# A change to a kernel

A Trainium2 kernel in Tile. Each change is traced through the code before it is run; then its result is given, and at the end why.

## The inputs

From the reference program:

~~~python
D_MODEL = 1024
BATCH = 1
SEQ = 1024
DEPTH = 1
DEC_BATCH = 8
DEC_SEQ = 1
PAST_LEN = 256
PAGE_SIZE = 128
N_HEADS = 8
KV_HEADS = 2
HEADS_PER_GROUP = N_HEADS // KV_HEADS
HEAD_DIM = 64
ROPE_DIM = HEAD_DIM // 4
ROPE_THETA = 500000.0
CMP_BLOCK = 32
CMP_STRIDE = 16
CMP_HIDDEN = 256
SEL_BLOCK = 64
N_SEL = 16
WINDOW = 512
Q_BLOCK = 128
FORCED_SCORE = 1e6
CONV_WIDTH = D_MODEL // 2
CONV_K = 3
ATTN_WIDTH = N_HEADS * HEAD_DIM
KV_WIDTH = KV_HEADS * HEAD_DIM
N_BRANCH = 2
SPLIT_SIZES = (ATTN_WIDTH, 6 * KV_WIDTH, 3 * N_HEADS, ATTN_WIDTH, 3 * CONV_WIDTH, CONV_WIDTH, N_BRANCH * D_MODEL)
IN_WIDTH = sum(SPLIT_SIZES)
RMS_EPS = 1e-6
kernel_name = "nsa_shortconv_gated_hybrid_step"
_drawn_inputs = setup_inputs
def setup_inputs(seed: int = 0) -> dict:
    key = jax.random.key(seed)
    ks = jax.random.split(key, 24)
    n_pages = PAST_LEN // PAGE_SIZE
    n_phys = (5 * DEC_BATCH * n_pages) // 4
    wbuf = min(WINDOW, PAST_LEN)
    f32 = jnp.float32
    def nrm(k, shape, s):
        return jax.random.normal(k, shape, f32) * s
    page_table = jax.random.permutation(ks[0], n_phys)[:DEC_BATCH * n_pages].reshape(DEC_BATCH, n_pages).astype(jnp.int32)
    return {
        "x_prompt": nrm(ks[1], (BATCH, SEQ, D_MODEL), 1.0),
        "x_sample": nrm(ks[2], (DEC_BATCH, DEC_SEQ, D_MODEL), 1.0),
        "cache_kv_pages": nrm(ks[3], (DEPTH, n_phys, PAGE_SIZE, 4, KV_HEADS, HEAD_DIM), 1.0),
        "state_win_kv": nrm(ks[4], (DEPTH, DEC_BATCH, wbuf, 2, KV_HEADS, HEAD_DIM), 1.0),
        "state_conv": nrm(ks[5], (DEPTH, DEC_BATCH, CONV_K - 1, CONV_WIDTH), 1.0),
        "page_table": page_table,
        "c_prompt": nrm(ks[6], (BATCH, D_MODEL), 1.0),
        "c_sample": nrm(ks[7], (DEC_BATCH, D_MODEL), 1.0),
        "w_ada": nrm(ks[8], (DEPTH, D_MODEL, 3 * D_MODEL), 0.5 * D_MODEL ** -0.5),
        "b_ada": nrm(ks[9], (DEPTH, 3 * D_MODEL), 0.01),
        "g_pre": 1.0 + nrm(ks[10], (DEPTH, D_MODEL), 0.02),
        "g_post": 1.0 + nrm(ks[11], (DEPTH, D_MODEL), 0.02),
        "w_in": nrm(ks[12], (DEPTH, D_MODEL, IN_WIDTH), D_MODEL ** -0.5),
        "pe_cmp": nrm(ks[13], (DEPTH, 2, CMP_BLOCK, HEAD_DIM), 0.02),
        "w_cmp1": nrm(ks[14], (DEPTH, 2, CMP_BLOCK * HEAD_DIM, CMP_HIDDEN), (CMP_BLOCK * HEAD_DIM) ** -0.5),
        "w_cmp2": nrm(ks[15], (DEPTH, 2, CMP_HIDDEN, HEAD_DIM), CMP_HIDDEN ** -0.5),
        "conv_w": nrm(ks[16], (DEPTH, CONV_K, CONV_WIDTH), CONV_K ** -0.5),
        "w_br_a": nrm(ks[17], (DEPTH, ATTN_WIDTH, D_MODEL), ATTN_WIDTH ** -0.5),
        "w_br_b": nrm(ks[18], (DEPTH, CONV_WIDTH, D_MODEL), CONV_WIDTH ** -0.5),
        "w_out": nrm(ks[19], (DEPTH, D_MODEL, D_MODEL), D_MODEL ** -0.5),
    }
def setup_inputs(seed=0):
    import zlib
    import numpy as np
    out = dict(_drawn_inputs(seed))
    spreads = {}
    factors = {'b_ada': 2.808, 'g_post': 8.0, 'pe_cmp': 8.0}
    for name, (base, spread) in spreads.items():
        noise = np.random.default_rng([zlib.crc32(name.encode()), seed]).standard_normal(out[name].shape)
        drawn = base * np.exp(spread * noise) if base else spread * noise
        out[name] = __import__('jax').numpy.asarray(drawn.astype(out[name].dtype))
    for name, factor in factors.items():
        out[name] = (out[name] * factor).astype(out[name].dtype)
    return out
~~~

## The kernel

This version passes the check below. Parts that the changes do not touch are left out, as marked.

~~~python
from contextlib import ExitStack
import numpy as np
import concourse.bass as bass
import concourse.tile as tile
from concourse import mybir
from concourse.masks import make_identity
import concourse._compat as _compat
def _quiet(msg, *args, **kwargs):
    pass
_compat.warn_once_per_call_stack = _quiet
bass.log.warn_once_per_call_stack = _quiet
F32 = mybir.dt.float32
# ... lines 13 to 15 left out
OP = mybir.AluOpType
AX = mybir.AxisListType
PSUM = bass.MemoryType.PSUM
D = 1024
T = 1024
NS = 8
TT = T + NS
CH = TT // 3
KT = D // 128
# ... lines 25 to 27 left out
EPS = 1.0e-6
def constants():
# ... lines 30 to 34 left out
    rope = np.stack([np.concatenate([co, co]), np.concatenate([-si, si])]).astype(np.float32)
# ... lines 36 to 59 left out
    return dict(k_rope=rope, k_big=big, k_smp=smsk.astype(np.float32), k_sel=sel)
def build(tc, I, O, stop=None, dbg=None):
# ... lines 62 to 65 left out
def _build(ctx, tc, nc, I, O, stop, dbg):
    def pool(name, side=None, ctx_=ctx, bufs=1):
        return ctx_.enter_context(tc.tile_pool(name=name, bufs=bufs, side=side, reuse_waits="tile"))
    def dma(out, in_):
        return nc.sync.dma_start(out, in_)
    V, A, P, PE = nc.vector, nc.scalar, nc.gpsimd, nc.tensor
# ... lines 72 to 74 left out
    def bank(tag):
        return psum.tile([128, 512], F32, name="ps" + tag, tag=tag, bufs=NB[tag])
    def f32(ap):
        return ap.bitcast(F32)
    def mm(out, lhsT, rhs, start, stop):
        PE.matmul(out, lhsT, rhs, start=start, stop=stop, skip_group_check=True)
    def copy(eng, out, in_):
        if eng is A:
            A.activation(out, in_, AF.Copy)
        else:
            eng.tensor_copy(out, in_)
    def sub(eng, out, a, b):
        eng.tensor_tensor(out=out, in0=a, in1=b, op=OP.subtract)
    ident = cst.tile([128, 128], F32, name="ident")
    make_identity(nc, ident)
    kbig = cst.tile([128, 768 + 120 + 1], F32, name="kbig")
    ksmp = cst.tile([64, 264], F32, name="ksmp")
    ksel = cst.tile([19, 153], F32, name="ksel")
    msk, cmsk, pmod = kbig[:, 0:768], kbig[:, 768:888], kbig[:, 888:889]
    prmT = cst.tile([128, 52], F32, name="prmT")
    cA = cst.tile([128, KT, 18], F32R, name="cA")
    cB = cst.tile([128, KT, 18], F32R, name="cB")
    mhalf = cst.tile([128, 1], F32, name="mhalf")
# ... lines 98 to 112 left out
    Hh = hp.tile([128, KT, TT], F32R, name="Hh")
    Hl = hp.tile([128, KT, TT], F32R, name="Hl")
    w_in = I["w_in"][0].rearrange("(k p) c -> p k c", p=128)
    class Weights:
# ... lines 117 to 121 left out
        def add(self, shape, srcs):
# ... lines 123 to 130 left out
        def load(self):
            if self.nl >= len(self.items) or self.nl >= self.nsp + 3:
                return
            shape, srcs = self.items[self.nl]
            t = wp.tile([128] + list(shape), F32, name="wraw", tag="wraw", bufs=3)
            for dst, src in srcs:
                dma(dst(t), src)
            self.raw[self.nl] = t
            self.nl += 1
        def do_split(self):
            n = self.nsp
            if n >= len(self.items) or n >= self.nr + 3:
                return
            self.load()
            shape, _ = self.items[n]
            r = self.raw.pop(n)
            h = wp.tile([128] + list(shape), F32R, name="wh", tag="wh", bufs=3)
            l = wp.tile([128] + list(shape), F32R, name="wl", tag="wl", bufs=3)
            copy(self.hi, h, r)
            sub(self.lo, l, r, h)
            self.split[n] = (h, l)
            self.nsp += 1
            self.load()
        def get(self):
            while self.nsp <= self.ng:
                self.do_split()
            r = self.split.pop(self.ng)
            self.ng += 1
            return r
        def release(self):
            self.nr += 1
            self.do_split()
    W = Weights()
    w1 = [I["w_cmp1"][0, i].rearrange("(k p) c -> p k c", p=128) for i in range(2)]
    def w1_items(kind):
        for j in range(8):
            W.add((2, 256), [(lambda t: t, w1[kind][:, 2 * j:2 * j + 2, :])])
    kvc = lambda k: [(KV0 + 128 * k, 128)]
    W.add_cols(kvc(0))
    W.add_cols(kvc(1))
    w1_items(0)
    W.add_cols(kvc(2))
    w1_items(1)
    for k in (3, 4, 5):
        W.add_cols(kvc(k))
    for j in range(4):
        W.add_cols([(Q0 + 64 * j, 64), (Q0 + 64 * (j + 4), 64)])
    def proj(evac, M=128):
        ws = [W.get(), W.get()]
        for c in range(3):
            acc = bank("acc")
            cs = slice(c * CH, (c + 1) * CH)
            for k in range(KT):
                wh, wl = ws[k // 4]
                o = acc[:M, :CH]
                mm(o, wh[:, k % 4, :], Hh[:, k, cs], k == 0, False)
                mm(o, wh[:, k % 4, :], Hl[:, k, cs], False, False)
                mm(o, wl[:, k % 4, :], Hh[:, k, cs], False, k == KT - 1)
                if c == 2 and k == 3:
                    W.release()
                if k < KT - 1:
                    yield (c, k)
            if c == 2:
                W.release()
            evac(c, acc[:M, :CH], cs)
            yield (c, KT - 1)
    def run(gen, hooks=None):
# ... lines 198 to 363 stand in the diff
    for j in range(2):
        src = I["page_table"]
        dma(pti[64 * j:64 * j + 64, :], bass.AP(tensor=src.tensor, offset=src.offset + j, ap=[[0, 64], [2, NS]]))
    copy(V, ptf, pti)
    V.tensor_scalar(ptf, ptf, 64.0, pmod, op0=OP.mult, op1=OP.add)
    for i, (mul, add) in enumerate(((4.0, 0.0), (4.0, 1.0), (2.0, 1.0))):
        for par in range(2):
            V.tensor_scalar(pif[:, i, :, par], ptf, 2.0 * mul, par * mul + add, op0=OP.mult, op1=OP.add)
    copy(V, idx, pif)
    cache = I["cache_kv_pages"][0]
    rows1 = cache.rearrange("n p k g d -> (n p k) (g d)")
    rows2 = cache.rearrange("n p (h k) g d -> (n p h) (k g d)", h=2)
    def gather(out, s, what):
        for par in range(2):
            nc.gpsimd.indirect_dma_start(
                out=out[:, par], out_offset=None, in_=rows2 if what == 2 else rows1,
                in_offset=bass.IndirectOffsetOnAxis(ap=idx[:, what, s, par:par + 1], axis=0))
# ... lines 381 to 401 stand in the diff
        pt = bank("T")
        for t in range(4):
            PE.transpose(pt[:, t * 128:(t + 1) * 128], raw[:, (t0 + t) * 128:(t0 + t + 1) * 128], ident)
        kvt = rp.tile([128, 4, 128], F32, name="kvt", tag="kvt", bufs=2)
        p4 = pt.rearrange("p (t c) -> p t c", t=4)
        if kind < 4 or hf == 1:
            copy(A, kvt, p4)
            if kind < 4:
                dst = O["kv_rows_prompt"][0, 0, t0 * 128:(t0 + 4) * 128, kind].rearrange(
                    "(t p) g d -> p t (g d)", p=128)
            else:
                dst = O["win_kv_prompt"][0, 0, :, kind - 4].rearrange("(t p) g d -> p t (g d)", p=128)
            dma(dst, kvt)
        if kind in (3, 5):
            v = VS[(kind - 3) // 2]
            pg = pt.rearrange("p (t g d) -> p t g d", t=4, g=2)
            hi = v[:, t0:t0 + 4, :, 0:64]
            copy(A, hi, pg)
            sub(V, v[:, t0:t0 + 4, :, 64:128], pg, hi)
    def sample_rows(kind):
        raw = raws[kind]
        pt = bank("T")
        PE.transpose(pt[:NS, 0:128], raw[:, T:TT], ident)
        copy(V, kvs[:, kind, :], pt[:NS, 0:128])
        if kind in (2, 4):
            copy(V, kn[:, kind // 2 - 1, :], raw[:, T:TT])
    def make_keys(kind):
        b = kind // 2 - 1
        raw = raws[kind]
        for g in range(2):
            r, o = slice(64 * g, 64 * g + 64), slice(64 - 64 * g, 128 - 64 * g)
            copy(A, KS[b][g][r, :], raw[r, 0:T])
            sub(V, KS[b][g][o, :], raw[r, 0:T], KS[b][g][r, :])
    NC = 386
    X = [xp.tile([128, 387, 8], F32R, name=f"X{i}") for i in range(2)]
    for t in X:
        V.memset(f32(t[:, 386]), 0.0)
    xf = xp.tile([128, 64, 8], F32, name="xf")
    w2r = xp.tile([128, 2, 2, 64], F32, name="w2r")
    w2h = xp.tile([128, 2, 2, 64], F32R, name="w2h")
    w2l = xp.tile([128, 2, 2, 64], F32R, name="w2l")
    hidp = {}
    G = {}
    def gathers(kind, s0, s1):
        for s in range(s0, s1):
            if s % 2 == 0:
                G[kind, s // 2] = xp.tile([128, 2, 2, 128], F32, name="G", tag="G", bufs=4)
            gather(G[kind, s // 2][:, s % 2], s, kind)
# ... lines 450 to 452 left out
    def x_sample(kind, s0):
        pt = bank("S")
        g2 = xp.tile([128, 2, 2, 128], F32, name="G2", tag="G2", bufs=1)
        for g in range(2):
            copy(A, g2[:, :, g, :].rearrange("p s (a d) -> p s a d", a=2),
                 G[kind, s0 // 2][:, :, :, 64 * g:64 * g + 64])
        for i in range(4):
            PE.transpose(pt[:, i * 128:(i + 1) * 128], g2[:, i // 2, i % 2, :], ident)
        split_x(slice(128 + 32 * s0, 128 + 32 * s0 + 64), pt.rearrange("p (c m) -> p c m", m=8))
    def x_prompt(kind, g):
        raw = raws[kind]
# ... lines 464 to 469 left out
    def compress1(kind):
        hidp[kind] = [bank("S"), bank("S")]
        for j in range(8):
            wh, wl = W.get()
            for jj in range(2):
                kt = 2 * j + jj
                c0, m = kt // 8, kt % 8
# ... lines 477 to 485 left out
    def compress_act(kind):
# ... lines 487 to 493 left out
        for hh in range(2):
# ... lines 495 to 501 left out
            V.tensor_scalar(y, ps[:, 0:NC], b[:, 0:1], 0.5, op0=OP.add, op1=OP.mult)
            V.scalar_tensor_tensor(y, t, 1.0, y, op0=OP.add, op1=OP.mult)
            copy(A, sh[:, hh, :], y)
            sub(V, sl[:, hh, :], y, sh[:, hh, :])
        sil[kind] = (sh, sl)
    def compress2(kind):
        sh, sl = sil[kind]
        ps = bank("T")
        for hh in range(2):
            wh, wl = (w[:, hh].rearrange("p a d -> p (a d)") for w in (w2h, w2l))
            mm(ps[:, 0:384], wh, sh[:, hh, 0:384], hh == 0, False)
            mm(ps[:, 0:384], wh, sl[:, hh, 0:384], False, False)
            mm(ps[:, 0:384], wl, sh[:, hh, 0:384], False, hh == 1)
        if kind == 0:
            for g in range(2):
                r, o = slice(64 * g, 64 * g + 64), slice(64 - 64 * g, 128 - 64 * g)
                src = ps[r, 64 * g:64 * g + 64]
                copy(V, kc[r, g, :], src)
                sub(V, kc[o, g, :], src, kc[r, g, :])
            copy(V, kcs, ps[:, 128:384])
        else:
            v = xp.tile([64, 2, 2, 64], F32, name="cv", tag="cv", bufs=1)
            for i in range(2):
                copy(V, v[:, :, i, :], ps[0:64, 0:128].rearrange("p (g c) -> p g c", g=2))
            vsm = xp.tile([128, 256], F32, name="cvs", tag="cvs", bufs=1)
            copy(A, vsm, ps[:, 128:384])
            pt = bank("T")
            for g in range(2):
                PE.transpose(pt[:, g * 64:g * 64 + 64], v[:, g].rearrange("p i c -> p (i c)"), ident[:64, :64])
            for i in range(2):
                PE.transpose(pt[:, 128 + i * 128:256 + i * 128], vsm[:, i * 128:(i + 1) * 128], ident)
            V.memset(f32(vc), 0.0)
            for g in range(2):
                src = pt[:, g * 64:g * 64 + 64]
                copy(V, vc[:, g, 0:64], src)
                sub(V, vc[0:64, g, 64:128], src[0:64], vc[0:64, g, 0:64])
            copy(V, vcs, pt[:, 128:384].rearrange("p (i c) -> p i c", i=2))
    def q_evac(j):
        def evac(c, acc, cs):
            A.activation(QO[:, j, cs], acc, AF.Copy, scale=-0.125)
            rope(QO[:, j, cs], c, cs)
# ... lines 543 to 556 stand in the diff
        x_prompt(1, 0)
        x_prompt(1, 1)
        x_pe(1)
    run(proj(kv_evac(2)), {(0, 1): lambda: h2(), (0, 2): lambda: compress2(0),
                           (0, 4): lambda: x_sample(1, 0), (1, 0): lambda: x_sample(1, 2),
                           (1, 4): lambda: x_sample(1, 4), (2, 0): lambda: x_sample(1, 6),
                           (2, 2): lambda: rows_out(1, 0), (2, 4): lambda: rows_out(1, 1),
                           (2, 6): lambda: sample_rows(1)})
    compress1(1)
    compress_act(1)
    make_keys(2)
    gen = proj(kv_evac(3))
# ... lines 569 to 575 stand in the diff
    def h4():
# ... lines 577 to 583 stand in the diff
    dma(gr, w_in[:, :, G0:G0 + 24])
    V.memset(f32(g56), 0.0)
    V.memset(f32(g24), 0.0)
    copy(V, g56[:, :, 0:24], gr)
    copy(V, g24[:, :, 0:24], gr)
    sub(V, g56[:, :, 32:56], gr, g56[:, :, 0:24])
    run(proj(q_evac(0)), {(0, 2): lambda: rows_out(5, 0), (0, 6): lambda: rows_out(5, 1),
                          (1, 0): lambda: sample_rows(5)})
    gz = gp.tile([56, TT], F32, name="gz")
    for c in range(3):
        acc = bank("acc")
        cs = slice(c * CH, (c + 1) * CH)
        for k in range(KT):
            mm(acc[:56, :CH], g56[:, k, :], Hh[:, k, cs], k == 0, False)
            mm(acc[:56, :CH], g24[:, k, :], Hl[:, k, cs], False, k == KT - 1)
        copy(A, gz[:, cs], acc[:56, :CH])
    def gates():
        pt = bank("T")
        for t in range(8):
            PE.transpose(pt[:, t * 56:(t + 1) * 56], gz[:, t * 128:(t + 1) * 128], ident[:56, :56])
        gt = gp.tile([128, 8, 56], F32, name="gt", tag="gt", bufs=1)
        copy(V, gt, pt[:, 0:448].rearrange("p (t c) -> p t c", t=8))
        V.tensor_tensor(out=gate, in0=gt[:, :, 0:24], in1=gt[:, :, 32:56], op=OP.add)
        A.activation(gate, gate, AF.Tanh, scale=0.5)
        V.tensor_scalar(gate, gate, 0.5, 0.5, op0=OP.mult, op1=OP.add)
        pt = bank("T")
        PE.transpose(pt[:NS, 0:56], gz[:, T:TT], ident[:56, :56])
        copy(V, gt[:NS, 0, :], pt[:NS, 0:56])
        V.tensor_tensor(out=gsm, in0=gt[:NS, 0, 0:24], in1=gt[:NS, 0, 32:56], op=OP.add)
        A.activation(gsm, gsm, AF.Tanh, scale=0.5)
        V.tensor_scalar(gsm, gsm, 0.5, 0.5, op0=OP.mult, op1=OP.add)
        for s in range(NS):
            dma(gsr[8 * s:8 * s + 8, :], gsm[s:s + 1, :].rearrange("o (h b) -> o h b", b=3))
        dma(O["kv_rows_sample"][0, :, 0].rearrange("s k g d -> s (k g d)"), kvs[:, 0:4, :].rearrange("s k c -> s (k c)"))
        dma(O["win_kv_sample"][0, :, 256].rearrange("s k g d -> s (k g d)"),
            kvs[:, 4:6, :].rearrange("s k c -> s (k c)"))
# ... lines 620 to 626 stand in the diff
    if stop == "q":
        att.close()
        return
    wba = I["w_br_a"][0].rearrange("(h j p) c -> h p j c", h=2, p=64)
    wbb = I["w_br_b"][0].rearrange("(k p) c -> p k c", p=128)
    wada = I["w_ada"][0].rearrange("(k p) c -> p k c", p=128)
    CONV = (CC0, CX0, CB0, CG0)
    for f in range(4):
        for c0 in CONV:
            W.add_cols([(c0 + 128 * f, 128)])
    for f in range(KT):
        W.add_cols([(GB0 + 128 * f, 128)])
        W.add((4, 128), [(lambda t: t, wbb[:, :, 128 * f:128 * f + 128])])
    for b in range(2):
        for k in range(KT):
            W.add((1, 512), [(lambda t: t, wada[:, k:k + 1, 2048 + 512 * b:2560 + 512 * b])])
    for j in range(4):
        W.add_cols([(ZA0 + 64 * j, 64), (ZA0 + 64 * (j + 4), 64)])
    for f in range(KT):
        W.add_cols([(GA0 + 128 * f, 128)])
# ... lines 647 to 655 stand in the diff
        u = sp.tile([128, TT + 2], F32, name="u", tag="u", bufs=1)
        wt = [prmT[:, 8 + 4 * j + f:9 + 4 * j + f] for j in range(3)]
        def e_cc(c, acc, cs):
            if c == 0:
                V.memset(u[:, 0:2], 0.0)
            copy(A, u[:, 2 + cs.start:2 + cs.stop], acc)
        def e_cx(c, acc, cs):
            us = u[:, 2 + cs.start:2 + cs.stop]
            V.tensor_tensor(out=us, in0=acc, in1=us, op=OP.mult)
            n = CH if c < 2 else CH - NS
            o = y[:, cs.start:cs.start + n]
            V.tensor_scalar(o, u[:, cs.start:cs.start + n], wt[0], None, op0=OP.mult)
            for j in (1, 2):
                V.scalar_tensor_tensor(o, u[:, cs.start + j:cs.start + j + n], wt[j], o, op0=OP.mult, op1=OP.add)
            if c == 2:
                o = y[:, T:TT]
                st = scT[:, f].rearrange("p (s j) -> p s j", j=2)
                V.tensor_scalar(o, st[:, :, 0], wt[0], None, op0=OP.mult)
                V.scalar_tensor_tensor(o, st[:, :, 1], wt[1], o, op0=OP.mult, op1=OP.add)
                V.scalar_tensor_tensor(o, u[:, T + 2:TT + 2], wt[2], o, op0=OP.mult, op1=OP.add)
                pt = bank("T")
                PE.transpose(pt[:10, 0:128], u[:, T:TT + 2], ident)
# ... lines 678 to 680 left out
        def e_cg(c, acc, cs):
            t = sp.tile([128, 512], F32, name="ct", tag="tmp", bufs=1)[:, 0:CH]
            A.activation(t, acc, AF.Tanh, scale=0.5)
            V.scalar_tensor_tensor(t, t, 1.0, acc, op0=OP.add, op1=OP.mult)
            V.scalar_tensor_tensor(y[:, cs], t, 0.5, y[:, cs], op0=OP.mult, op1=OP.mult)
        for e in (e_cc, e_cx, e_cb, e_cg):
            yield from proj(e)
# ... lines 688 to 707 left out
    WMAX = {0: 64, 1: 1024, 2: 640}
# ... lines 709 to 730 left out
    def a_steps(u):
        hh, lo = None, None
        u.P = ap.tile([128, 4, WMAX[u.br]], F32, name=f"P{u.br}", tag=f"P{u.br}", bufs=1)
        u.mx = ap.tile([128, 4, 2], F32, name="mx", tag="mx", bufs=3)
        u.sm = ap.tile([128, 8], F32, name="sm", tag="sm", bufs=3)
        if u.br == 0:
            K = kc[:, u.g, :]
        else:
            K = KS[u.br - 1][u.g]
        k0 = u.blocks[0] * 128
        r = slice(64 * u.g, 64 * u.g + 64)
        for j in range(4):
            hh, lo = QT[u.i]
            for ci, (o, n, m) in enumerate(u.ch):
# ... lines 745 to 750 left out
                if ci == len(u.ch) - 1:
                    A.activation(u.P[:, j, 0:u.n], u.P[:, j, 0:u.n], AF.Exp, bias=u.mx[:, j, ci:ci + 1], scale=-1.0,
                                 accum_out=u.sm[:, j:j + 1])
# ... lines 754 to 768 left out
    def b_steps(u):
# ... lines 770 to 787 left out
        for n, kb in enumerate(u.blocks):
# ... lines 789 to 800 left out
        if u.br == 2:
            o = OB.pop(key)
            r = slice(64 * u.g, 64 * u.g + 64)
            tmp = ap.tile([128, 512], F32, name="ot", tag="tmp", bufs=1)[0:64].rearrange("p (j q) -> p j q", j=4)
# ... lines 805 to 822 left out
    for n in range(len(units) + LAG):
# ... lines 824 to 842 left out
                next(lb)
                ib += 1
            advance(share)
        for _ in lb:
            pass
        for _ in la:
            pass
    for _ in filler:
        pass
    actx.close()
    att.close()
    if dbg is not None and "o" in dbg:
        dma(O["dq"], QO)
        for f in range(3):
            dma(O["dy"][f], YB[f])
# ... lines 858 to 871 stand in the diff
        if n % 24 == 8 and n // 24 < 3:
            f = n // 24
            copy(A, YH[:, f, :], YB[f])
            sub(V, YL[:, f, :], YB[f], YH[:, f, :])
# ... lines 876 to 886 stand in the diff
        V.memset(qd, 0.0)
        V.memset(qa, 0.0)
        for g in range(2):
            r = slice(64 * g, 64 * g + 64)
            src = QO[r, :, T:TT].rearrange("p j s -> p s j")
            copy(V, qa[r].rearrange("p (s h) -> p s h", h=8)[:, :, 4 * g:4 * g + 4], src)
            for s in range(NS):
                copy(V, qd[r, s, 8 * s + 4 * g:8 * s + 4 * g + 4], QO[r, :, T + s])
        yield
        os_ = bank("O")[:, 0:64]
        def softmax(ps, n, mask, gcol):
            p = sp.tile([64, 264], F32, name="sP", tag="sP", bufs=2)
            st = sp.tile([64, 4], F32, name="st", tag="st", bufs=2)
            if mask is not None:
                V.tensor_tensor_reduce(out=p[:, :n], in0=ps, in1=mask, scale=1.0, scalar=0.1 * BIG,
                                       op0=OP.add, op1=OP.min, accum_out=st[:, 0:1])
                src = p[:, :n]
            else:
                V.tensor_reduce(out=st[:, 0:1], in_=ps, axis=AX.X, op=OP.min)
                src = ps
            A.activation(p[:, :n], src, AF.Exp, bias=st[:, 0:1], scale=-1.0, accum_out=st[:, 1:2])
# ... lines 908 to 911 left out
        def transposed(p):
            pt = bank("T")
            for i in range(2):
                PE.transpose(pt[:, 64 * i:64 * i + 64], p[:, 128 * i:128 * i + 128], ident[:64, :64])
            t = sp.tile([128, 2, 64], F32, name="sPT", tag="sPT", bufs=2)
            copy(V, t, pt[:, 0:128].rearrange("p (i r) -> p i r", i=2))
            return t
        ps = bank("S")[:64, 0:256]
        mm(ps, qa, kcs, True, True)
        p = softmax(ps, 256, ksmp[:, 0:256], 0)
# ... lines 922 to 924 left out
        for i in range(2):
            mm(os_, vcs[:, i, :], pT[:, i, :], i == 0, False)
        yield
        for b in range(2):
# ... lines 929 to 959 left out
            mm(os_, kvs[:, 3 + 2 * b, :], pn, False, False)
            for s in range(NS):
                for i in range(2):
                    mm(os_[:, 8 * s:8 * s + 8], vals[s][:, i, 128:256], pT[:, i, 8 * s:8 * s + 8], False,
# ... lines 964 to 966 left out
        for g in range(2):
            r = slice(64 * g, 64 * g + 64)
            copy(V, QO[r, :, T:TT].rearrange("p j s -> p s j"),
                 os_[r].rearrange("p (s h) -> p s h", h=8)[:, :, 4 * g:4 * g + 4])
    def branch_mm(acc, w, Xh, Xl, cs):
        wh, wl = w
        for k in range(4):
            mm(acc, wh[:, k, :], Xh[:, k, cs], k == 0, False)
            mm(acc, wh[:, k, :], Xl[:, k, cs], False, False)
            mm(acc, wl[:, k, :], Xh[:, k, cs], False, k == 3)
    steps = sample_steps()
    for f in range(KT):
        def e_gb(c, acc, cs):
            A.activation(M[:, f, cs], acc, AF.Tanh, scale=0.5)
        for c, k in proj(e_gb):
            if k in (3, 7):
                next(steps, None)
        w = W.get()
        for c in range(3):
            acc = bank("acc")[:, :CH]
            cs = slice(c * CH, (c + 1) * CH)
            branch_mm(acc, w, YH, YL, cs)
            V.scalar_tensor_tensor(M[:, f, cs], M[:, f, cs], 1.0, acc, op0=OP.add, op1=OP.mult)
        W.release()
    for _ in steps:
        pass
    sctx.close()
    bctx.close()
    ggp = pool("ggp", "left")
    GG = ggp.tile([128, D], F32, name="GG")
    GS = ggp.tile([NS, D], F32, name="GS")
    ogctx = ExitStack()
    op_ = pool("og", "left", ogctx)
# ... lines 1000 to 1006 stand in the diff
    gps = tp.tile([128, D], F32, name="gps")
    src = I["g_post"]
    dma(gps, bass.AP(tensor=src.tensor, offset=src.offset, ap=[[0, 128], [1, D]]))
    for b in range(2):
        acc = bank("acc")
        for k in range(KT):
            wh, wl = W.get()
            mm(acc[:18, :], cA[:, k, :], wh[:, 0, :], k == 0, False)
            mm(acc[:18, :], cB[:, k, :], wl[:, 0, :], False, k == KT - 1)
            W.release()
        copy(A, gm[0:18, 512 * b:512 * b + 512], acc[:18, :])
    for b in range(2):
        cs = slice(512 * b, 512 * b + 512)
        ps = bank("S")
        mm(ps, ksel[:, 9:137], gm[:, cs], True, True)
        V.tensor_tensor(out=GG[:, cs], in0=ps, in1=gps[:, cs], op=OP.mult)
        ps = bank("S")
        mm(ps[:NS, :], ksel[:, 137:145], gm[:, cs], True, True)
        V.tensor_tensor(out=GS[:, cs], in0=ps[:NS, :], in1=gps[:NS, cs], op=OP.mult)
    for j in range(4):
        def e_za(c, acc, cs):
            t = tp.tile([128, CH], F32, name="zt", tag="zt", bufs=2)
            A.activation(t, acc, AF.Tanh, scale=0.5)
            V.scalar_tensor_tensor(t, t, 1.0, acc, op0=OP.add, op1=OP.mult)
            V.scalar_tensor_tensor(t, t, 0.5, QO[:, j, cs], op0=OP.mult, op1=OP.mult)
            copy(A, OAh[:, j, cs], t)
            sub(V, OAl[:, j, cs], t, OAh[:, j, cs])
        for _ in proj(e_za):
            pass
    tctx.close()
    qctx.close()
    sgp = pool("sgp", "left", ogctx)
    sg = sgp.tile([128, KT, TT], F32, name="sg")
    for f in range(KT):
        def e_ga(c, acc, cs):
            A.activation(sg[:, f, cs], acc, AF.Tanh, scale=0.5)
        for _ in proj(e_ga):
            pass
    hctx.close()
    wo = pool("wo", "right")
# ... lines 1047 to 1066 left out
    def finish(ps, n, x, g, dst):
        sq = ob.tile([128, 512], F32, name="sq", tag="sq", bufs=1)
# ... lines 1069 to 1072 left out
        V.tensor_tensor(out=st[:n, 2:3], in0=st[:n, 0:1], in1=st[:n, 1:2], op=OP.add)
        V.tensor_scalar(st[:n, 2:3], st[:n, 2:3], 1.0 / D, EPS, op0=OP.mult, op1=OP.add)
        P.tensor_tensor(out=st[:n, 3:4], in0=st[:n, 2:3], in1=mhalf[:n], op=OP.pow)
# ... lines 1076 to 1086 left out
    xsm = ob.tile([NS, D], F32, name="xsm")
    dma(xsm, I["x_sample"][:, 0, :])
    ps = [bank("S"), bank("S")]
    for h in range(2):
        cs = slice(512 * h, 512 * h + 512)
# ... lines 1092 to 1098 left out
        ps = [bank("T"), bank("T")]
# ... lines 1100 to 1103 left out
    def split_m(t):
        ts = slice(128 * t, 128 * t + 128)
# ... lines 1106 to 1118 left out
        ps = [bank(tag), bank(tag)]
# ... lines 1120 to 1131 left out
_OUTS = {'y_prompt': (1, 1024, 1024), 'y_sample': (8, 1, 1024), 'kv_rows_prompt': (1, 1, 1024, 4, 2, 64),
# ... lines 1133 to 1135 left out
def kernel(**inputs):
# ... lines 1137 to 1141 left out
    I = {n: nc.dram_tensor(n, a.shape, mybir.dt.from_np(a.dtype), kind="ExternalInput").ap()
         for n, a in arrays.items()}
    O = {n: nc.dram_tensor(n, s, F32, kind="ExternalOutput").ap() for n, s in _OUTS.items()}
# ... lines 1145 to 1148 left out
~~~

## The check

Each version is built for the chip and then run in the instruction-level simulator with its race detector on. The run must end, and the outputs must be finite and agree with the reference within bounds. A version can fail by a data race, a semaphore race, a deadlock, NaN or inf, wrong values, a read of memory that it has not written, or a refusal by the build. The simulator fills memory that was never written with NaN and refuses most reads of bytes that still belong to an earlier tile. Tile gives a tile its slot at its first write; tiles of one tag take their slots in the order in which the code first writes them, while other ready work may be reordered; a deadlock over slots is found when the kernel is built.

## Change 1, to the kernel above

~~~diff
--- before.py
+++ after.py
@@ -198,166 +198,202 @@
         for ck in gen:
             if hooks and ck in hooks:
                 hooks[ck]()
-    with ExitStack() as sctx:
-        sp = pool("start", "right", sctx)
-        prm = sp.tile([52, 128], F32, name="prm")
-        ct = sp.tile([9, D], F32, name="ct")
-        sct = sp.tile([16, 512], F32, name="sct")
-        wa = I["w_ada"][0].rearrange("(k p) c -> p k c", p=128)
-        wraw, xs, ss = {}, {}, {}
-        def load_ada(b):
-            for q in range(4):
-                t = sp.tile([128, 2, 512], F32, name="ar", tag="ar", bufs=6)
-                dma(t, wa[:, 2 * q:2 * q + 2, b * 512:(b + 1) * 512])
-                wraw[b, q] = t
-        def load_x(t):
-            if t < 8:
-                x = sp.tile([128, D], F32, name="x", tag="x", bufs=6)
-                dma(x, I["x_prompt"][0, t * 128:(t + 1) * 128, :])
-            else:
-                x = sp.tile([NS, D], F32, name="xsm")
-                dma(x, I["x_sample"][:, 0, :])
-            xs[t] = x
-        dma(ct[0:1, :], I["c_prompt"])
-        dma(ct[1:9, :], I["c_sample"])
-        load_ada(2)
-        load_x(0)
-        dma(ksel, I["k_sel"])
-        mod = sp.tile([19, 2 * D], F32, name="mod")
-        dma(mod[18:19, :], I["b_ada"][:, 0:2 * D])
-        dma(prm[0:8, :], I["g_pre"][0].rearrange("(a b) -> a b", b=128))
-        dma(prm[8:20, :], I["conv_w"][0].rearrange("j (a b) -> (j a) b", b=128))
-        dma(prm[20:52, :], I["pe_cmp"][0].rearrange("k (a c) b -> (k a) (c b)", c=2))
-        th = sp.tile([9, D], F32, name="th")
-        A.activation(th, ct, AF.Tanh, scale=0.5)
-        V.scalar_tensor_tensor(th, th, 1.0, ct, op0=OP.add, op1=OP.mult)
+    rctx = ExitStack()
+    rp = pool("p1", "left", rctx)
+    tabs = rp.tile([128, 2, TT], F32, name="tabs")
+    P.memset(tabs[:, 0, :], 1.0)
+    P.memset(tabs[:, 1, :], 0.0)
+    sctx = ExitStack()
+    sp = pool("start", "right", sctx)
+    prm = sp.tile([52, 128], F32, name="prm")
+    ct = sp.tile([128, D], F32, name="x", tag="x", bufs=5)[0:9]
+    wa = I["w_ada"][0].rearrange("(k p) c -> p k c", p=128)
+    wraw, xs, ss = {}, {}, {}
+    def load_ada(b):
+        for q in range(4):
+            t = sp.tile([128, 2, 512], F32, name="ar", tag="ar", bufs=5)
+            dma(t, wa[:, 2 * q:2 * q + 2, b * 512:(b + 1) * 512])
+            wraw[b, q] = t
+    def load_x(t):
+        if t < 8:
+            x = sp.tile([128, D], F32, name="x", tag="x", bufs=5)
+            dma(x, I["x_prompt"][0, t * 128:(t + 1) * 128, :])
+        else:
+            x = sp.tile([NS, D], F32, name="xsm")
+            dma(x, I["x_sample"][:, 0, :])
+        xs[t] = x
+    dma(ct[0:1, :], I["c_prompt"])
+    dma(ct[1:9, :], I["c_sample"])
+    load_ada(2)
+    load_x(0)
+    dma(ksel, I["k_sel"])
+    dma(prm[0:8, :], I["g_pre"][0].rearrange("(a b) -> a b", b=128))
+    dma(prm[8:20, :], I["conv_w"][0].rearrange("j (a b) -> (j a) b", b=128))
+    dma(prm[20:52, :], I["pe_cmp"][0].rearrange("k (a c) b -> (k a) (c b)", c=2))
+    th = sp.tile([128, D], F32, name="sq", tag="sq", bufs=1)[0:9]
+    A.activation(th, ct, AF.Tanh, scale=0.5)
+    V.scalar_tensor_tensor(th, th, 1.0, ct, op0=OP.add, op1=OP.mult)
+    pt = bank("T")
+    for k in range(KT):
+        PE.transpose(pt[:, k * 9:(k + 1) * 9], th[:, k * 128:(k + 1) * 128], ident[:9, :9])
+    cf = sp.tile([128, KT, 9], F32, name="cf")
+    V.tensor_scalar(cf, pt[:, 0:72].rearrange("p (k c) -> p k c", c=9), 0.5, None, op0=OP.mult)
+    V.memset(f32(cB), 0.0)
+    copy(V, cA[:, :, 0:9], cf)
+    sub(V, cA[:, :, 9:18], cf, cA[:, :, 0:9])
+    copy(V, cB[:, :, 0:9], cf)
+    def norm_x(t):
+        n = 128 if t < 8 else NS
+        x = xs[t]
+        sq = sp.tile([128, D], F32, name="sq", tag="sq", bufs=1)
+        ss = sp.tile([128, 2], F32, name="ss", tag="ss", bufs=3)
+        A.activation(sq[:n], x, AF.Square, accum_out=ss[:n, 0:1])
+        V.tensor_scalar(ss[:n, 1:2], ss[:n, 0:1], 1.0 / D, EPS, op0=OP.mult, op1=OP.add)
+        P.tensor_tensor(out=ss[:n, 0:1], in0=ss[:n, 1:2], in1=mhalf[:n], op=OP.pow)
+        V.tensor_scalar(x, x, ss[:n, 0:1], None, op0=OP.mult)
+    xT = sp.tile([128, KT, 384], F32, name="xT")
+    mods = {}
+    def ada(b):
+        ps = bank("acc")
+        for q in range(4):
+            r = wraw.pop((b, q))
+            for j in range(2):
+                k = 2 * q + j
+                h = sp.tile([128, 512], F32R, name="ah", tag="ah", bufs=4)
+                l = sp.tile([128, 512], F32R, name="al", tag="al", bufs=4)
+                copy(A, h, r[:, j, :])
+                sub(P if k % 4 == 1 and b != 1 else V, l, r[:, j, :], h)
+                mm(ps[:18, :], cA[:, k, :], h, k == 0, False)
+                mm(ps[:18, :], cB[:, k, :], l, False, k == KT - 1)
+        m = sp.tile([19, 512], F32, name="mod", tag="mod", bufs=2)
+        A.dma_start(m[18:19, :], I["b_ada"][:, b * 512:(b + 1) * 512])
+        mods[b] = (ps, m)
+    def ada_end(b):
+        ps, m = mods.pop(b)
+        copy(V, m[0:18, :], ps[:18, :])
         pt = bank("T")
-        for k in range(KT):
-            PE.transpose(pt[:, k * 9:(k + 1) * 9], th[:, k * 128:(k + 1) * 128], ident[:9, :9])
-        cf = sp.tile([128, KT, 9], F32, name="cf")
-        V.tensor_scalar(cf, pt[:, 0:72].rearrange("p (k c) -> p k c", c=9), 0.5, None, op0=OP.mult)
-        V.memset(f32(cB), 0.0)
-        copy(V, cA[:, :, 0:9], cf)
-        sub(V, cA[:, :, 9:18], cf, cA[:, :, 0:9])
-        copy(V, cB[:, :, 0:9], cf)
-        def norm_x(t):
+        for f in range(4):
+            mm(pt[:, f * 9:(f + 1) * 9], m[:, f * 128:(f + 1) * 128], ksel[:, 0:9], True, True)
+        return pt[:, 0:36].rearrange("p (f c) -> p f c", c=9)
+    mA = sp.tile([128, KT, 9], F32, name="mA")
+    mB = sp.tile([128, KT, 9], F32, name="mB")
+    def scale_done(b, ps):
+        f0 = 4 * (b - 2)
+        for f in range(4):
+            V.tensor_scalar(mA[:, f0 + f, :], ps[:, f, :], 1.0, prmT[:, f0 + f:f0 + f + 1],
+                            op0=OP.add, op1=OP.mult)
+    def trans_x(ts, f):
+        pt = bank("S")
+        o = 0
+        for t in ts:
             n = 128 if t < 8 else NS
-            x = xs[t]
-            sq = sp.tile([128, D], F32, name="sq", tag="sq", bufs=1)
-            ss = sp.tile([128, 2], F32, name="ss", tag="ss", bufs=3)
-            A.activation(sq[:n], x, AF.Square, accum_out=ss[:n, 0:1])
-            V.tensor_scalar(ss[:n, 1:2], ss[:n, 0:1], 1.0 / D, EPS, op0=OP.mult, op1=OP.add)
-            P.tensor_tensor(out=ss[:n, 0:1], in0=ss[:n, 1:2], in1=mhalf[:n], op=OP.pow)
-            V.tensor_scalar(x, x, ss[:n, 0:1], None, op0=OP.mult)
-        xT = sp.tile([128, KT, 384], F32, name="xT")
-        mods = {}
-        def ada(b):
-            ps = bank("acc")
-            for q in range(4):
-                r = wraw.pop((b, q))
-                for j in range(2):
-                    k = 2 * q + j
-                    h = sp.tile([128, 512], F32R, name="ah", tag="ah", bufs=4)
-                    l = sp.tile([128, 512], F32R, name="al", tag="al", bufs=4)
-                    copy(A, h, r[:, j, :])
-                    sub(P if k % 4 == 1 and b != 1 else V, l, r[:, j, :], h)
-                    mm(ps[:18, :], cA[:, k, :], h, k == 0, False)
-                    mm(ps[:18, :], cB[:, k, :], l, False, k == KT - 1)
-            m = mod[:, b * 512:(b + 1) * 512]
-            copy(V, m[0:18, :], ps[:18, :])
-            pt = bank("T")
-            for f in range(4):
-                mm(pt[:, f * 9:(f + 1) * 9], m[:, f * 128:(f + 1) * 128], ksel[:, 0:9], True, True)
-            return pt[:, 0:36].rearrange("p (f c) -> p f c", c=9)
-        mA = sp.tile([128, KT, 9], F32, name="mA")
-        mB = sp.tile([128, KT, 9], F32, name="mB")
-        def scale_done(b, ps):
-            f0 = 4 * (b - 2)
-            for f in range(4):
-                V.tensor_scalar(mA[:, f0 + f, :], ps[:, f, :], 1.0, prmT[:, f0 + f:f0 + f + 1],
-                                op0=OP.add, op1=OP.mult)
-        def trans_x(ts, f):
-            pt = bank("S")
-            o = 0
-            for t in ts:
-                n = 128 if t < 8 else NS
-                PE.transpose(pt[:, o:o + n], xs[t][:, f * 128:(f + 1) * 128], ident[:n, :n])
-                o += n
-            return pt
-        def make_h(f, src, c0, n):
-            cs = slice(c0, c0 + n)
-            A.activation(Hh[:, f, cs], src, AF.Identity, bias=mB[:, f, 0:1], scale=mA[:, f, 0:1])
-            tmp = sp.tile([128, 384], F32, name="htmp", tag="htmp", bufs=3)
-            V.tensor_scalar(tmp[:, :n], src, mA[:, f, 0:1], mB[:, f, 0:1], op0=OP.mult, op1=OP.add)
-            sub(P if f % 3 == 2 else V, Hl[:, f, cs], tmp[:, :n], Hh[:, f, cs])
-        load_ada(0)
-        load_x(1)
-        load_ada(3)
-        load_x(2)
-        pt = bank("T")
-        PE.transpose(pt[:, 0:52], prm, ident[:52, :52])
-        copy(V, prmT, pt[:, 0:52])
-        norm_x(0)
-        scale_done(2, ada(2))
-        for i in range(3):
-            W.load()
-        load_ada(1)
-        for t in (3, 4, 5, 6, 7, 8):
-            load_x(t)
-        dma(kbig, I["k_big"])
-        dma(ksmp, I["k_smp"])
-        dma(sct, I["state_conv"][0].rearrange("s j c -> (s j) c"))
-        norm_x(1)
-        copy(V, mB[:, 0:4, :], ada(0))
-        norm_x(2)
-        for f in range(KT):
-            copy(A if f % 2 else V, xT[:, f, :], trans_x((0, 1, 2), f)[:, 0:384])
-        scale_done(3, ada(3))
-        for f in range(4):
-            make_h(f, xT[:, f, :], 0, 384)
-        W.do_split()
-        W.do_split()
-        copy(V, mB[:, 4:8, :], ada(1))
-        for f in range(4, KT):
-            make_h(f, xT[:, f, :], 0, 384)
-        for t in (3, 4, 5):
-            norm_x(t)
-        for f in range(KT):
-            make_h(f, trans_x((3, 4, 5), f)[:, 0:384], 384, 384)
-        for t in (6, 7, 8):
-            norm_x(t)
-        hs = sp.tile([128, KT, NS], F32, name="hs")
-        for f in range(KT):
-            pt = trans_x((6, 7, 8), f)
-            make_h(f, pt[:, 0:256], 768, 256)
-            V.tensor_tensor(out=hs[:, f, :], in0=pt[:, 256:264], in1=mA[:, f, 1:9], op=OP.mult)
-        V.tensor_tensor(out=hs, in0=hs, in1=mB[:, :, 1:9], op=OP.add)
-        copy(V, Hh[:, :, T:TT], hs)
-        sub(V, Hl[:, :, T:TT], hs, Hh[:, :, T:TT])
+            PE.transpose(pt[:, o:o + n], xs[t][:, f * 128:(f + 1) * 128], ident[:n, :n])
+            o += n
+        return pt
+    def make_h(f, src, c0, n):
+        cs = slice(c0, c0 + n)
+        A.activation(Hh[:, f, cs], src, AF.Identity, bias=mB[:, f, 0:1], scale=mA[:, f, 0:1])
+        tmp = sp.tile([128, 384], F32, name="htmp", tag="htmp", bufs=2)
+        V.tensor_scalar(tmp[:, :n], src, mA[:, f, 0:1], mB[:, f, 0:1], op0=OP.mult, op1=OP.add)
+        sub(P if f % 3 == 2 else V, Hl[:, f, cs], tmp[:, :n], Hh[:, f, cs])
+    load_ada(0)
+    load_x(1)
+    load_ada(3)
+    load_x(2)
+    for i in range(3):
+        W.load()
+    load_ada(1)
+    for t in (3, 4, 5, 6, 7, 8):
+        load_x(t)
+    for i in range(2):
+        for h in range(2):
+            dma(tabs[64 * h:64 * h + 16, i, :], I["k_rope"][i])
+    dma(kbig, I["k_big"])
+    dma(ksmp, I["k_smp"])
+    sct = sp.tile([128, D], F32, name="x", tag="x", bufs=5)[0:16, 0:512]
+    dma(sct, I["state_conv"][0].rearrange("s j c -> (s j) c"))
+    pt = bank("T")
+    PE.transpose(pt[:, 0:52], prm, ident[:52, :52])
+    copy(V, prmT, pt[:, 0:52])
+    ada(2)
+    norm_x(0)
+    ada(0)
+    scale_done(2, ada_end(2))
+    norm_x(1)
+    ada(3)
+    copy(V, mB[:, 0:4, :], ada_end(0))
+    norm_x(2)
+    ada(1)
+    scale_done(3, ada_end(3))
+    for f in range(KT):
+        copy(A if f % 2 else V, xT[:, f, :], trans_x((0, 1, 2), f)[:, 0:384])
+    W.do_split()
+    W.do_split()
+    for f in range(4):
+        make_h(f, xT[:, f, :], 0, 384)
+    copy(V, mB[:, 4:8, :], ada_end(1))
+    for f in range(4, KT):
+        make_h(f, xT[:, f, :], 0, 384)
+    for t in (3, 4, 5):
+        norm_x(t)
+    def group1(f):
+        make_h(f, trans_x((3, 4, 5), f)[:, 0:384], 384, 384)
+    hs = sp.tile([128, KT, NS], F32, name="hs")
+    def group2(f):
+        pt = trans_x((6, 7, 8), f)
+        make_h(f, pt[:, 0:256], 768, 256)
+        V.tensor_tensor(out=hs[:, f, :], in0=pt[:, 256:264], in1=mA[:, f, 1:9], op=OP.mult)
+        V.tensor_tensor(out=hs[:, f, :], in0=hs[:, f, :], in1=mB[:, f, 1:9], op=OP.add)
+        copy(V, Hh[:, f, T:TT], hs[:, f, :])
+        sub(V, Hl[:, f, T:TT], hs[:, f, :], Hh[:, f, T:TT])
+    def start_end():
         pt = bank("T")
         for f in range(4):
             PE.transpose(pt[:, f * 16:(f + 1) * 16], sct[:, f * 128:(f + 1) * 128], ident[:16, :16])
         copy(V, scT, pt[:, 0:64].rearrange("p (f c) -> p f c", c=16))
+        sctx.close()
+    SHUF = [(r + 8 if r < 8 else r - 8) if r < 16 else r for r in range(32)]
+    def rope(raw, c, cs):
+        pr = rp.tile([128, CH], F32, name="pr", tag="pr", bufs=2)
+        V.stream_shuffle(pr, raw, SHUF)
+        V.tensor_tensor(out=pr, in0=pr, in1=tabs[:, 1, cs], op=OP.mult)
+        P.tensor_tensor(out=raw, in0=raw, in1=tabs[:, 0, cs], op=OP.mult)
+        V.tensor_tensor(out=raw, in0=raw, in1=pr, op=OP.add)
+    raws = {}
+    def kv_evac(kind):
+        raws[kind] = rp.tile([128, TT], F32, name="kvraw", tag="kvraw", bufs=2)
+        def evac(c, acc, cs):
+            copy(A, raws[kind][:, cs], acc)
+            if kind % 2 == 0:
+                rope(raws[kind][:, cs], c, cs)
+        return evac
+    gen0 = proj(kv_evac(0))
+    for c, k in gen0:
+        if c == 0:
+            group1(k)
+            if k == 5:
+                for t in (6, 7, 8):
+                    norm_x(t)
+        elif c == 1:
+            group2(k)
+            if k == KT - 1:
+                start_end()
+                break
     if dbg is not None and "h" in dbg:
+        for _ in gen0:
+            pass
         dma(O["dh"], f32(Hh)); dma(O["dl"], f32(Hl))
     if stop == "h":
+        rctx.close()
         return
     att = ExitStack()
     qctx = ctx.enter_context(ExitStack())
     qp = pool("qp", "right", qctx)
-    kp = pool("kp", "left", att)
+    kp = pool("kp", "right", att)
     QO = qp.tile([128, 4, TT], F32, name="QO")
     KS = [[kp.tile([128, T], F32R, name=f"K{b}{g}") for g in range(2)] for b in range(2)]
-    p1 = ExitStack()
-    rp = pool("p1", "right", p1)
     xctx = ExitStack()
     xp = pool("xp", "left", xctx)
-    tabs = rp.tile([128, 2, TT], F32, name="tabs")
-    V.memset(tabs[:, 0, :], 1.0)
-    V.memset(tabs[:, 1, :], 0.0)
-    for i in range(2):
-        for h in range(2):
-            dma(tabs[64 * h:64 * h + 16, i, :], I["k_rope"][i])
     pti = rp.tile([128, NS], I32, name="pti")
     ptf = rp.tile([128, NS], F32, name="ptf")
     pif = rp.tile([128, 3, NS, 2], F32, name="pif")
@@ -381,21 +417,6 @@
     dma(O["win_kv_sample"][0, :, 0:256].rearrange("s t a g d -> s (t a g d)"),
         I["state_win_kv"][0].rearrange("s t a g d -> s (t a g d)"))
     dma(O["conv_state_sample"][0, :, 0, :], I["state_conv"][0, :, 1, :])
-    SHUF = [(r + 8 if r < 8 else r - 8) if r < 16 else r for r in range(32)]
-    def rope(raw, c, cs):
-        pr = rp.tile([128, CH], F32, name="pr", tag="pr", bufs=2)
-        V.stream_shuffle(pr, raw, SHUF)
-        V.tensor_tensor(out=pr, in0=pr, in1=tabs[:, 1, cs], op=OP.mult)
-        P.tensor_tensor(out=raw, in0=raw, in1=tabs[:, 0, cs], op=OP.mult)
-        V.tensor_tensor(out=raw, in0=raw, in1=pr, op=OP.add)
-    raws = {}
-    def kv_evac(kind):
-        raws[kind] = rp.tile([128, TT], F32, name="kvraw", tag="kvraw", bufs=2)
-        def evac(c, acc, cs):
-            copy(A, raws[kind][:, cs], acc)
-            if kind % 2 == 0:
-                rope(raws[kind][:, cs], c, cs)
-        return evac
     def rows_out(kind, hf):
         raw = raws[kind]
         t0 = 4 * hf
@@ -543,14 +564,15 @@
         return evac
     gathers(0, 0, 8)
     x_pe(0)
-    run(proj(kv_evac(0)), {(1, 0): lambda: x_sample(0, 0), (1, 4): lambda: x_sample(0, 2),
-                           (2, 0): lambda: x_sample(0, 4), (2, 4): lambda: x_sample(0, 6)})
-    gathers(1, 0, 8)
+    run(gen0)
     def h1():
         x_prompt(0, 0)
         x_prompt(0, 1)
-    run(proj(kv_evac(1)), {(0, 2): h1, (1, 0): lambda: rows_out(0, 0), (1, 4): lambda: rows_out(0, 1),
-                           (2, 0): lambda: sample_rows(0)})
+    run(proj(kv_evac(1)), {(0, 3): h1, (0, 4): lambda: rows_out(0, 0), (0, 7): lambda: rows_out(0, 1),
+                           (1, 2): lambda: x_sample(0, 0), (1, 5): lambda: x_sample(0, 2),
+                           (2, 0): lambda: sample_rows(0),
+                           (2, 2): lambda: x_sample(0, 4), (2, 5): lambda: x_sample(0, 6)})
+    gathers(1, 0, 8)
     compress1(0)
     compress_act(0)
     def h2():
@@ -569,7 +591,7 @@
     run(gen, {(0, 2): lambda: rows_out(2, 0), (0, 5): lambda: rows_out(2, 1), (1, 0): lambda: sample_rows(2),
               (1, 4): lambda: compress2(1)})
     xctx.close()
-    vp = pool("vp", "left", att)
+    vp = pool("vp", "right", att)
     VS = [vp.tile([128, 8, 2, 128], F32R, name=f"V{b}") for b in range(2)]
     run(proj(kv_evac(4)), {(0, 2): lambda: rows_out(3, 0), (0, 6): lambda: rows_out(3, 1),
                            (1, 0): lambda: sample_rows(3)})
@@ -577,7 +599,8 @@
         make_keys(4)
     run(proj(kv_evac(5)), {(0, 1): h4, (0, 4): lambda: rows_out(4, 0), (1, 0): lambda: rows_out(4, 1),
                            (1, 4): lambda: sample_rows(4)})
-    gp = pool("gp", "left", p1)
+    gctx = ExitStack()
+    gp = pool("gp", "left", gctx)
     gr = gp.tile([128, KT, 24], F32, name="gr")
     g56 = gp.tile([128, KT, 56], F32R, name="g56")
     g24 = gp.tile([128, KT, 56], F32R, name="g24")
@@ -620,7 +643,8 @@
     run(proj(q_evac(1)), {(1, 0): gates})
     run(proj(q_evac(2)))
     run(proj(q_evac(3)))
-    p1.close()
+    gctx.close()
+    rctx.close()
     if dbg is not None and "q" in dbg:
         dma(O["dq"], QO); dma(O["dkc"], f32(kc)); dma(O["dvc"], f32(vc)); dma(O["dg"], gate)
         dma(O["dkcs"], kcs); dma(O["dvcs"], vcs)
@@ -647,9 +671,9 @@
     for f in range(KT):
         W.add((4, 128), [(lambda t, h=h: t[64 * h:64 * h + 64], wba[h, :, :, 128 * f:128 * f + 128]) for h in range(2)])
     yctx = ExitStack()
-    yp = pool("yp", "right", yctx)
+    yp = pool("yp", "left", yctx)
     actx = ExitStack()
-    ap = pool("ap", "right", actx)
+    ap = pool("ap", "left", actx)
     YB = [yp.tile([128, TT], F32, name=f"YB{f}") for f in range(3)]
     csr = cst.tile([10, 512], F32, name="csr")
     def conv_tiles(f, y, sp):
@@ -858,14 +882,12 @@
     if stop == "o":
         yctx.close()
         return
-    mp = pool("mp", "left")
-    M = mp.tile([128, KT, TT], F32, name="M")
     bctx = ExitStack()
-    bp = pool("bp", "left", bctx)
+    bp = pool("bp", "right", bctx)
     YH = bp.tile([128, 4, TT], F32R, name="YH")
     YL = bp.tile([128, 4, TT], F32R, name="YL")
     zctx = ExitStack()
-    zp = pool("zp", "right", zctx)
+    zp = pool("zp", "left", zctx)
     y3 = zp.tile([128, TT], F32, name="y3")
     conv3 = conv_tiles(3, y3, zp)
     for n, _ in enumerate(conv3):
@@ -876,11 +898,13 @@
     copy(A, YH[:, 3, :], y3)
     sub(V, YL[:, 3, :], y3, YH[:, 3, :])
     zctx.close()
-    yctx.close()
     dma(O["conv_state_prompt"][0, 0], csr[0:2, :])
     dma(O["conv_state_sample"][0, :, 1, :], csr[2:10, :])
+    yctx.close()
+    mp = pool("mp", "left")
+    M = mp.tile([128, KT, TT], F32, name="M")
     sctx = ExitStack()
-    sp = pool("smp", "right", sctx)
+    sp = pool("smp", "left", sctx)
     def sample_steps():
         qd = sp.tile([128, NS, 64], F32, name="qd")
         qa = sp.tile([128, 64], F32, name="qa")
@@ -1000,7 +1024,7 @@
     OAh = op_.tile([128, 4, TT], F32R, name="OAh")
     OAl = op_.tile([128, 4, TT], F32R, name="OAl")
     tctx = ExitStack()
-    tp = pool("tp", "right", tctx)
+    tp = pool("tp", "left", tctx)
     wa = I["w_ada"][0].rearrange("(k p) c -> p k c", p=128)
     gm = tp.tile([19, D], F32, name="gm")
     dma(gm[18:19, :], I["b_ada"][:, 2048:3072])
~~~

### Trace

1. The hunks, in the diff's order.
- Hunk 1: `p1` opens early on the left. The `with` block around `start` becomes a plain `sctx = ExitStack()`, closed in `start_end`. `ct` and `sct` share tag `x` (bufs 5), `th` shares `sq`, `ar` goes 6 to 5, `htmp` 3 to 2, and `mod` becomes a two-slot tag filled by `A.dma_start`. `ada` splits into `ada` and `ada_end`. `group1`, `group2` and `start_end` run inside `gen0`. `kp` moves right.
- Hunk 2: `rope`/`kv_evac` leave their old place.
- Hunk 3: hooks move to `proj(kv_evac(1))`; `gathers(1, 0, 8)` moves after it.
- Hunks 4 to 7: `vp` right; `gp` in `gctx`; closes of `gctx`, `rctx`; `yp`, `ap` left.
- Hunks 8 to 10: `bp` right, `zp` left, `M` allocated after `yctx.close()`, `smp` and `tp` left.

2. Does `gen0` read columns of `Hh`/`Hl` before they exist? CH = 1032/3 = 344. Trip c=0 reads 0:344, written by `make_h(f, xT[:, f, :], 0, 384)` for all eight f ahead of the loop. Trip c=1 reads 344:688. `group1(k)` writes 384:768 at each yield (0,0) to (0,7), and (0,7) is yielded after the evac, before the first c=1 matmul. Trip c=2 reads 688:1032. `group2(k)` writes 768:1024 and T:TT at (1,0) to (1,7), and the `break` comes at (1,7). `gen0` keeps its name, so the break does not end the generator, and `run(gen0)` resumes at c=2. Every column is written first.

3. Are the x tiles normalised before `group2`? At (0,5) the code runs `norm_x` for 6, 7 and 8; `group2(0)` comes at (1,0). `hs` is now written per f, and its slice `mB[:, f, 1:9]` is filled by `ada_end(0)` or `ada_end(1)`. The per-f shapes are [128, 8] on both sides. Closed.

4. Can tag `x` deadlock? The order of first writes is ct, x0, x1, x2, x3, x4, x5, x6, x7, sct, with five slots. ct to x3 fill them. x4 needs ct's slot, free after the `th` product. x5, x6 and x7 need those of x0, x1 and x2, free after the eight `trans_x((0, 1, 2), f)`. sct needs one of x3 to x5, free after `group1(7)`. Does anything up to `group1(7)` need a DMA behind sct? All x loads, tables and ada loads stand earlier. W items 0 to 2 were loaded by the three `W.load()` calls. `gen0` takes items 0 and 1, split by the two `W.do_split()` calls. Item 3's load may stand behind sct, but the first matmuls that use further items come after `gen0`. No cycle.

5. Tag `ar`, five slots, sixteen tiles: tile 6 (ada(0) q1) needs the slot of ada(2) q0; tile 12 needs tile 7 (ada(0) q2); tile 16 needs tile 11 (ada(3) q2). Each is consumed by an `ada` whose inputs load earlier, with `load_x(0..2)` ahead of `load_ada(1)`. Tag `sq`, one slot: `th` is read by the eight transposes before `norm_x(0)` writes `sq`. Both progress.

6. Are the split `ada` calls paired correctly? The order is ada(2), ada(0), end(2), ada(3), end(0), ada(1), end(3), end(1). At most two `mods` entries live. `mod` slots: 2 in slot 0, 0 in slot 1, 3 waits for end(2)'s matmuls, 1 waits for end(0)'s. Each of those ends stands before its waiter in the code. Two `acc` banks are live at once; `NB` is left out, but if there were one, the copy in `ada_end(2)` needs only ada(2)'s finished sum and does not depend on ada(0). Row 18 comes from `b_ada[:, b*512:(b+1)*512]`, rows 0:18 from the copy, so all 19 rows are written before the matmul against `ksel[:, 0:9]`. `prmT` is now written before `scale_done(2)`.

7. Are the new operands legal? `A.dma_start` moves DRAM to SBUF, with no cast, from the ACT queue; the Trainium skill lists ACT as an HWDGE issuer. `P.memset` writes SBUF `tabs`; the DMAs over partitions 0:16 and 64:80 overwrite it in tracked order. The V operations in `group2` have one PSUM input each. The partial views `[0:9]` and `[0:16, 0:512]` are read only where DMAs or activations wrote them.

8. Space in the first phase, in bytes per partition. Old `start`: prm 512, ct 4096, sct 2048, ar 24576, x 24576, xsm 4096, mod 8192, th 4096, cf 288, sq 4096, ss 96 padded, xT 12288, ah/al 16384, mA/mB 576, htmp 4608, hs 256: 110784. New `start`: 512+20480+20480+4096+4096+288+96+12288+16384+4096+576+3072+256 = 86720. `p1` printed tiles: tabs 8256, pti 32, ptf 32, pif 192, pr 2752, kvraw 8256, kvt 4096: 23616. New sum 110336, below 110784. Some tile creations are left out; the printed ones do not grow the total.

9. Pool nesting. Left: p1, then xp on top, closed; gp, closed by `gctx` before `rctx`; yp, ap closed by actx; zp, closed before yctx; mp, smp, closed; ggp, og, tp, closed before sgp. Right: start closed in `start_end`; qp, kp, vp closed by att; bp closed by bctx; qctx, then hctx. Each close takes the top of its side. Do late tiles in a lower pool work, such as kvt in p1 under xp? `csr = cst.tile` is likewise made while later pools are open. `rope` in `q_evac(3)` still uses `pr` before `rctx.close()`.

10. After `sctx.close()`, does anything read `start`? `scT` is copied before the close, and `hs`, `mA`, `mB` end in `group2`. `gen0` at c=2 uses W, Hh, Hl, tabs, pr and raws. None lies in `start`.

11. Hunk 3: `x_prompt(0, g)` at (0,3) reads `raws[0]`, completed by `run(gen0)`. `rows_out` and `sample_rows(0)` come before kind 2 takes the `kvraw` slot. Tag G, four slots: kind 0 fills them; the four `x_sample(0, s0)` calls at (1,2), (1,5), (2,2), (2,5) read them; only then does `gathers(1, 0, 8)` write. `compress1(0)` follows all of them. Samples write blocks 128 to 383; the bounds of the prompt's blocks are left out, but kind 1 already runs prompt first and samples after.

12. YB is copied into YH/YL in the conv3 loop, before `yctx.close()`; M is first written in `e_gb` afterwards. The riskiest new access is `gen0`'s read of columns filled during its own trips, closed by `group2(k)` at (1,7) ahead of c=2. The `sct` slot wait is the next. The remaining doubt is space and the bank counts in unprinted lines. The forecast is that the version passes.

Verdict before the run: it passes the check (chance of passing: 83 in 100).

### Result

The version passed the check.

## Why change 1 passed

A near version was refused by the build:

~~~text
ValueError: Not enough space for pool "start" with 100.1875 kb per partition, max_allocated=0 in MemoryType.SB. There was 85.375 kb per partition left
  Pool allocated at kernel.py:68
  line 1164, in kernel: build(tc, I, O)
  line 63, in build: with ExitStack() as ctx:
~~~

From that version to this one (the hunks that bear on the fault; 2 others are left out):

~~~diff
--- before.py
+++ after.py
@@ -201,9 +201,11 @@
     rctx = ExitStack()
     rp = pool("p1", "left", rctx)
+    tabs = rp.tile([128, 2, TT], F32, name="tabs")
+    P.memset(tabs[:, 0, :], 1.0)
+    P.memset(tabs[:, 1, :], 0.0)
     sctx = ExitStack()
     sp = pool("start", "right", sctx)
     prm = sp.tile([52, 128], F32, name="prm")
-    ct = sp.tile([9, D], F32, name="ct")
-    sct = sp.tile([16, 512], F32, name="sct")
+    ct = sp.tile([128, D], F32, name="x", tag="x", bufs=5)[0:9]
     wa = I["w_ada"][0].rearrange("(k p) c -> p k c", p=128)
     wraw, xs, ss = {}, {}, {}
@@ -226,10 +228,8 @@
     load_x(0)
     dma(ksel, I["k_sel"])
-    mod = sp.tile([19, 2 * D], F32, name="mod")
-    dma(mod[18:19, :], I["b_ada"][:, 0:2 * D])
     dma(prm[0:8, :], I["g_pre"][0].rearrange("(a b) -> a b", b=128))
     dma(prm[8:20, :], I["conv_w"][0].rearrange("j (a b) -> (j a) b", b=128))
     dma(prm[20:52, :], I["pe_cmp"][0].rearrange("k (a c) b -> (k a) (c b)", c=2))
-    th = sp.tile([9, D], F32, name="th")
+    th = sp.tile([128, D], F32, name="sq", tag="sq", bufs=1)[0:9]
     A.activation(th, ct, AF.Tanh, scale=0.5)
     V.scalar_tensor_tensor(th, th, 1.0, ct, op0=OP.add, op1=OP.mult)
@@ -266,5 +266,9 @@
                 mm(ps[:18, :], cA[:, k, :], h, k == 0, False)
                 mm(ps[:18, :], cB[:, k, :], l, False, k == KT - 1)
-        m = mod[:, b * 512:(b + 1) * 512]
+        m = sp.tile([19, 512], F32, name="mod", tag="mod", bufs=2)
+        A.dma_start(m[18:19, :], I["b_ada"][:, b * 512:(b + 1) * 512])
+        mods[b] = (ps, m)
+    def ada_end(b):
+        ps, m = mods.pop(b)
         copy(V, m[0:18, :], ps[:18, :])
         pt = bank("T")
@@ -290,5 +294,5 @@
         cs = slice(c0, c0 + n)
         A.activation(Hh[:, f, cs], src, AF.Identity, bias=mB[:, f, 0:1], scale=mA[:, f, 0:1])
-        tmp = sp.tile([128, 384], F32, name="htmp", tag="htmp", bufs=3)
+        tmp = sp.tile([128, 384], F32, name="htmp", tag="htmp", bufs=2)
         V.tensor_scalar(tmp[:, :n], src, mA[:, f, 0:1], mB[:, f, 0:1], op0=OP.mult, op1=OP.add)
         sub(P if f % 3 == 2 else V, Hl[:, f, cs], tmp[:, :n], Hh[:, f, cs])
@@ -307,18 +306,31 @@
     for t in (3, 4, 5, 6, 7, 8):
         load_x(t)
+    for i in range(2):
+        for h in range(2):
+            dma(tabs[64 * h:64 * h + 16, i, :], I["k_rope"][i])
     dma(kbig, I["k_big"])
     dma(ksmp, I["k_smp"])
+    sct = sp.tile([128, D], F32, name="x", tag="x", bufs=5)[0:16, 0:512]
     dma(sct, I["state_conv"][0].rearrange("s j c -> (s j) c"))
+    pt = bank("T")
+    PE.transpose(pt[:, 0:52], prm, ident[:52, :52])
+    copy(V, prmT, pt[:, 0:52])
+    ada(2)
+    norm_x(0)
+    ada(0)
+    scale_done(2, ada_end(2))
     norm_x(1)
-    copy(V, mB[:, 0:4, :], ada(0))
+    ada(3)
+    copy(V, mB[:, 0:4, :], ada_end(0))
     norm_x(2)
+    ada(1)
+    scale_done(3, ada_end(3))
     for f in range(KT):
         copy(A if f % 2 else V, xT[:, f, :], trans_x((0, 1, 2), f)[:, 0:384])
-    scale_done(3, ada(3))
+    W.do_split()
+    W.do_split()
     for f in range(4):
         make_h(f, xT[:, f, :], 0, 384)
-    W.do_split()
-    W.do_split()
-    copy(V, mB[:, 4:8, :], ada(1))
+    copy(V, mB[:, 4:8, :], ada_end(1))
     for f in range(4, KT):
         make_h(f, xT[:, f, :], 0, 384)
~~~

The place most likely to break was SBUF space, because `p1`, on the left, is now open while `start` is open on the right. The near version's message gives both sums: `start` needed 100.1875 kb and 85.375 kb was left, which is 102592 bytes against 87424.

The near version's tiles add up to exactly 102592 when each of the three `ss` buffers is padded to 32 bytes. This version's tiles add up to 86720 bytes (84.6875 KiB). The near version's other `p1` lines are not printed; if `tabs` only moves within `p1`, the room left is the same and about 704 bytes are spare.

The 15872 bytes saved come from these lines:
- `ct` as a tag `x` tile: 4096
- `sct` as a tag `x` tile: 2048
- `th` as a tag `sq` tile: 4096
- `mod` as two [19, 512] slots: 4096
- `htmp` with `bufs=2`: 1536

At least 15168 bytes had to go, so with any one of these undone the pool would not fit (by count, not run).

The message, together with the recount, gives the deciding rule: a pool needs room for all its tags on top of the pools still open.

The shared slots stay safe. `th` is read by the eight transposes before `norm_x(0)` writes `sq`. The DMA into `sct` stands earlier in the code than `group1(7)`, but it waits for a slot, that of `x3` in tag order, which the transposes of `group1(7)` free.

On a chip. No chip run of this version is shown, and a pass in the simulator leaves that open.

The trace in hindsight. The forecast was right. Step 8 decided it. Its sums recount: `start` 110784 before, 86720 now, `p1` 23616, together 110336, so 448 bytes below the old total. The near message is consistent with this: 87424 + 23616 = 111040 bytes for both pools, if its `p1` held the same tiles. One sentence of step 7 is false as written: not every V operation in `group2` has a PSUM input, since the addition of `mB`, the copy into `Hh` and the subtractions into `Hl` read SBUF alone. At most one PSUM input each is what holds, and the legality it argues for stands.

Step 6 on a single `acc` bank rests on the left-out `NB`. It also passes over the subtractions of `ada(0)`, which stand before the copy of `ada_end(2)` on the vector engine and wait for `al` slots. The pass shows that the real count works.

Steps 9 and 11 lean on left-out lines for the other pools and for the prompt's block bounds. The run settles space, nesting and slot order for the build and the simulator.

To carry over. When a pool is opened earlier so that it overlaps a startup pool, add both pools' tiles in bytes with their `bufs` and padding, and compare with the total that built before. Then check that the first write of each tile moved into a shared tag can wait for the slot's last reader, and that this reader does not itself depend on work behind that write.
